# A change to a kernel

A Trainium2 kernel in Tile for eight cores. Each change is traced through the code before it is run; then its result is given, and at the end why.

## The inputs

From the reference program:

~~~python
D_MODEL = 1024
BATCH = 1
SEQ = 2048
DEPTH = 1
N_MEM = 256
HEAD_DIM = 64
SB_HEADS = 6
DSA_HEADS = 6
MEM_HEADS = 4
SB_W = SB_HEADS * HEAD_DIM
DSA_W = DSA_HEADS * HEAD_DIM
MEM_W = MEM_HEADS * HEAD_DIM
MIX_W = SB_W + DSA_W + MEM_W
KV_RANK = 128
IDX_HEADS = 8
IDX_DIM = 32
TOPK_MAX = 256
N_BUCKETS = 32
MAX_DISTANCE = 128
BLOCK_Q = 128
RMS_EPS = 1e-6
IN_SPLITS = (SB_W, SB_W, SB_W, SB_W,
             DSA_W, KV_RANK, DSA_W, IDX_HEADS * IDX_DIM, IDX_DIM, IDX_HEADS,
             MEM_W, MEM_W)
IN_COLS = sum(IN_SPLITS)
kernel_name = "hymba_sb_dsa_mem_hybrid"
_drawn_inputs = setup_float32
def setup_float32(seed: int = 0) -> dict:
    key = jax.random.key(0)
    ks = jax.random.split(key, 12)
    f32 = jnp.float32
    x = jax.random.normal(ks[0], (BATCH, SEQ, D_MODEL), f32)
    mem = jax.random.normal(ks[1], (BATCH, N_MEM, D_MODEL), f32)
    pre_norm_g = 1.0 + 0.05 * jax.random.normal(ks[2], (DEPTH, D_MODEL), f32)
    post_norm_g = 1.0 + 0.05 * jax.random.normal(ks[3], (DEPTH, D_MODEL), f32)
    w_in = jax.random.normal(ks[4], (DEPTH, D_MODEL, IN_COLS), f32) * D_MODEL ** -0.5
    w_uk = jax.random.normal(ks[5], (DEPTH, KV_RANK, DSA_HEADS, HEAD_DIM), f32) * KV_RANK ** -0.5
    w_uv = jax.random.normal(ks[6], (DEPTH, KV_RANK, DSA_HEADS, HEAD_DIM), f32) * KV_RANK ** -0.5
    kv_norm_g = 1.0 + 0.05 * jax.random.normal(ks[7], (DEPTH, KV_RANK), f32)
    w_mem_kv = jax.random.normal(ks[8], (DEPTH, D_MODEL, 2 * MEM_W), f32) * D_MODEL ** -0.5
    w_out = jax.random.normal(ks[9], (DEPTH, MIX_W, D_MODEL), f32) * MIX_W ** -0.5
    rel_bias = 0.5 * jax.random.normal(ks[10], (N_BUCKETS, DSA_HEADS), f32)
    return {"x": x, "mem": mem, "pre_norm_g": pre_norm_g, "post_norm_g": post_norm_g,
            "w_in": w_in, "w_uk": w_uk, "w_uv": w_uv, "kv_norm_g": kv_norm_g,
            "w_mem_kv": w_mem_kv, "w_out": w_out, "rel_bias": rel_bias}
def setup_float32(seed=0):
    import zlib
    import numpy as np
    out = dict(_drawn_inputs(seed))
    spreads = {}
    factors = {'kv_norm_g': 4.053}
    for name, (base, spread) in spreads.items():
        noise = np.random.default_rng([zlib.crc32(name.encode()), seed]).standard_normal(out[name].shape)
        drawn = base * np.exp(spread * noise) if base else spread * noise
        out[name] = __import__('jax').numpy.asarray(drawn.astype(out[name].dtype))
    for name, factor in factors.items():
        out[name] = (out[name] * factor).astype(out[name].dtype)
    return out
def setup_inputs():
    return {k: jnp.asarray(v).astype(jnp.bfloat16) for k, v in setup_float32(0).items()}
~~~

## The kernel

This version passes the check below. Parts that the changes do not touch are left out, as marked.

~~~python
import contextlib
import math
import numpy as np
import ml_dtypes
import concourse.bass as bass
import concourse.tile as tile
from concourse.libnrt import PhysicalAddress, get_dma_mask_from_physical, logical_to_physical_core_id
from concourse import mybir
from concourse.bass_isa import ReduceOp
from concourse.alu_op_type import AluOpType as A
AF = mybir.ActivationFunctionType
F32 = mybir.dt.float32
BF = mybir.dt.bfloat16
FH = mybir.dt.float16
FR = mybir.dt.float32r
PSUM = bass.MemoryType.PSUM
DRAM = bass.MemoryType.DRAM
ET = mybir.EngineType
D = 1024
S = 2048
NQ = 256
HD = 64
EPS = 1e-6
TOPK = 256
N_COARSE = 7
N_FINE = 10
F0 = 8
AHEAD_CARRY = 2
C_SBQ, C_SBK, C_SBV, C_SBG = 0, 384, 768, 1152
C_DQ, C_CKV, C_DG, C_IQ, C_IK, C_IW, C_MQ, C_MG = 1536, 1920, 2048, 2432, 2688, 2720, 2728, 2984
NCOL = 3240
def input_shard_spec():
    return {"w_mem_kv": (None, None, ("core_a", "core_b", "hbm"))}
def _bucket(n):
    n = np.maximum(n, 0)
    nf = np.maximum(n, 1).astype(np.float32)
    large = 16 + (np.log(nf / np.float32(16)) / np.float32(math.log(8.0)) * np.float32(16)).astype(np.int32)
    return np.where(n < 16, n, np.minimum(large, 31))
# ... lines 39 to 41 left out
    ident = np.eye(128, dtype=np.float32)
# ... lines 43 to 68 left out
def kernel(tc, ins, outs):
# ... lines 70 to 77 left out
    noff = [0]
    nn = [256 - 16 * j for j in range(16)]
    for j in range(16):
        noff.append(noff[-1] + nn[j])
    NT = noff[16]
    pid = nc.sync.partition_id()
    evs = [0]
    def evac(out_, in_, scale=None):
        evs[0] += 1
        if evs[0] % 2:
            if scale is None:
                return nc.vector.tensor_copy(out_, in_)
            else:
                return nc.vector.tensor_scalar(out_, in_, scale, None, A.mult)
        else:
            return nc.scalar.activation(out_, in_, AF.Copy, scale=1.0 if scale is None else scale)
    def held(on, f, *args, **kw):
        one = f(*args, **kw)
        for o in on if isinstance(on, list) else [on]:
            tc.add_manual_dep(one.ins, o.ins.name, mybir.DependencyInfo(
                mybir.DependencyClass.Sync, mybir.DependencyReason.DATA), reason="held")
        return one
    stack = contextlib.ExitStack()
    with stack:
        per = stack.enter_context(tc.tile_pool(name="per", bufs=1))
        tmp = stack.enter_context(tc.tile_pool(name="tmp", bufs=2))
        rl = stack.enter_context(tc.tile_pool(name="rl", bufs=8))
        ov = stack.enter_context(tc.tile_pool(name="ov", bufs=1))
        ps = stack.enter_context(tc.tile_pool(name="ps", bufs=1, space=PSUM))
        def bank(shape, dt, nm, b):
            return ps.tile(shape, dt, name=nm, offset=2048 * b)
        MSG = 768 + 256 + 256 + 256 + 128
        com = per.tile([128, 336], BF, name="com")
        core = per.tile([128, 1056], BF, name="core")
        Qa = per.tile([128, 6, 256], BF, name="Qa")
        msgall = per.tile([128, 8, MSG], BF, name="msgall")
        qlat = per.tile([128, 6, 256], BF, name="qlat")
        mqT = per.tile([128, 2, 256], BF, name="mqT")
        gate = per.tile([128, 8, 256], BF, name="gate")
        mix = per.tile([128, 8, 256], BF, name="mix")
        iq4 = per.tile([128, 4, 8, 16], FR, name="iq4")
        identh = per.tile([128, 128], FH, name="identh")
        Wall = per.tile([128, 16, 32], FH, name="Wall")
        Dt = per.tile([128, 6, 32], BF, name="Dt")
        ones = per.tile([128, 128], BF, name="ones")
        selg = per.tile([128, 4], BF, name="selg")
        qlatF = per.tile([128, 6, 256], BF, name="qlatF")
        Ex = per.tile([128, 6, 32], BF, name="Ex")
        safe = per.tile([128, 8], F32, name="safe")
        flag = per.tile([128, 1], mybir.dt.int32, name="flag")
        zer = per.tile([128, 512], BF, name="zer")
        wuv = per.tile([128, 6, 64], BF, name="wuv")
        rstd = per.tile([128, 4], F32, name="rstd")
        mhalf = per.tile([128, 1], F32, name="mhalf")
        kvg = per.tile([128, 2], F32, name="kvg")
        hl = per.tile([128, 1], F32, name="hl")
        preg = per.tile([128, 8], BF, name="preg")
        pregf = per.tile([128, 8], F32, name="pregf")
        kvgb = per.tile([128, 1], BF, name="kvgb")
        rb = per.tile([32, 6], BF, name="rb")
        rb31 = per.tile([32, 6], BF, name="rb31")
        rbd = per.tile([32, 6], BF, name="rbd")
        ss = per.tile([128, 4], F32, name="ss")
        css = per.tile([128, 2], F32, name="css")
        am = per.tile([128, 8], F32, name="am")
        ident, tri, selc = com[:, 0:128], com[:, 128:256], com[:, 256:272]
        Mq, sbm, sb01 = core[:, 0:1024], core[:, 1024:1040], core[:, 1040:1056]
        ejb = com[:, 288:336]
        o_ = [0]
        def place(nbytes):
            a = o_[0]
            o_[0] += (nbytes + 31) // 32 * 32
            return a
        O_WQ = place(32768)
        O_WK = place(14336)
        O_WI = place(4736)
        O_XKT = place(4096)
        O_XQ = place(4096)
        O_MEM = place(4096)
        O_MT = place(4096)
        O_WM = place(2048)
        O_MSG = place(3328)
        O_KT = place(1536)
        O_IK = place(1024)
        place(256)
        O_XQT = place(4096)
        O_WU = place(4096)
        O_KE = place(12288)
        O_KO = place(12288)
        O_IKA = place(8192)
        O_S = place(12288)
        O_SB = place(6144)
        O_J = place(6144)
        def ovt(shape, dt, nm, off):
            return ov.tile(shape, dt, name=nm, offset=off)
# ... lines 173 to 187 left out
        KE = ovt([128, 3, 2048], BF, "KE", O_KE)
        KO = ovt([128, 3, 2048], BF, "KO", O_KO)
        ikall = ovt([128, 8, 256], FR, "ikall", O_IKA)
        xk = ovt([128, 2, 1024], BF, "xk", O_S)
        jks = [ovt([128, 1024], BF, f"jk{i}", O_J + 2048 + 2048 * i) for i in range(2)]
        xns = [ovt([128, 1024], FH, f"xn{i}", O_S + 8192 + 2048 * i) for i in range(2)]
        wxk = ovt([128, 8, 128], BF, "wxk", O_S + 4096)
        wxw = ovt([128, 8, 128], BF, "wxw", O_S + 6144)
        x2 = ins["x"][0]
        wi = ins["w_in"][0].rearrange("(k p) c -> p k c", p=128)
        nc.sync.dma_start(xk[:], x2[bass.ds(pid * 256, 256), :].rearrange("(a p) d -> p a d", p=128))
        nc.sync.dma_start(com[:], com_d[:, :])
        xs = x2.rearrange("(i e) d -> i e d", e=8)
        nc.sync.dma_start(xq[:], xs[:, bass.ds(pid, 1), :].rearrange("(a p) e d -> p a (e d)", p=128))
        nc.sync.dma_start(preg[:], ins["pre_norm_g"][0].rearrange("(k p) -> p k", p=128),
                          allow_slow_non_contiguous=True)
        nc.sync.dma_start(wi_[:], wi[:, :, C_IQ:C_MQ])
        nc.sync.dma_start(KE[64:96, 0, :], carry_d[:, :])
        nc.sync.dma_start(rb[:], ins["rel_bias"][:, :])
        nc.sync.dma_start(rb31[:], ins["rel_bias"][31:32, :].partition_broadcast(32))
        oh = ovt([32, 32 * 128], BF, "oh", O_SB)
        nc.sync.dma_start(oh[:], oh_d[bass.ds(pid, 1), :, :].rearrange("a p c -> p (a c)"))
        nc.sync.dma_start(wk[:, :, 0:384], wi[:, :, C_SBK:C_SBV])
        nc.sync.dma_start(wk[:, :, 384:768], wi[:, :, C_SBV:C_SBG])
        nc.sync.dma_start(wk[:, :, 768:896], wi[:, :, C_CKV:C_DG])
        nc.sync.dma_start(memx[:], ins["mem"][0].rearrange("(a p) d -> p a d", p=128))
        nc.sync.dma_start(wm[:, :, 0, :], ins["w_mem_kv"][0].rearrange("(k p) c -> p k c", p=128))
        nc.vector.memset(mhalf[:], -0.5)
        nc.vector.memset(ones[:], 1.0)
        nc.vector.memset(zer[:], 0.0)
        nc.vector.memset(selg[:], 0.0)
        nc.vector.memset(selg[:, 0:1], 1.0 / 45.0)
        nc.vector.memset(selg[0:64, 1:2], 1.0 / 16.0)
        nc.vector.memset(selg[64:128, 2:3], 1.0 / 16.0)
        nc.vector.memset(selg[0:64, 3:4], 1.0 / 400.0)
        nc.vector.tensor_copy(identh[:], ident)
        nc.vector.memset(Wall[:].rearrange("p g m -> p (g m)").bitcast(F32), 0.0)
        nc.vector.memset(Qa[:].rearrange("p h q -> p (h q)").bitcast(F32), 0.0)
        nc.vector.tensor_copy(hl[:], com[:, 272:273])
        nc.vector.tensor_copy(pregf[:], preg[:])
        lastn = [None, None]
        def normT(src, i0, xt):
            for a in range(2):
                jk = jks[a]
                nc.scalar.activation(jk[:], src[:, a, :], AF.Square, accum_out=ss[:, i0 + a:i0 + a + 1])
                ms = tmp.tile([128, 1], F32, tag="ms", name="ms")
                nc.vector.tensor_scalar(ms[:], ss[:, i0 + a:i0 + a + 1], 1.0 / D, EPS, A.mult, A.add)
                lastn[0] = nc.gpsimd.tensor_tensor(rstd[:, i0 + a:i0 + a + 1], ms[:], mhalf[:, 0:1], A.pow)
                xn = xns[a]
                nc.vector.tensor_scalar(xn[:], src[:, a, :], rstd[:, i0 + a:i0 + a + 1], None, A.mult)
                pt = bank([128, 8, 128], FH, "pt", 2 + a)
                for k in range(8):
                    nc.tensor.transpose(pt[:, k, :], xn[:, k * 128:(k + 1) * 128], identh[:])
                lastn[1] = nc.vector.tensor_tensor(
                    xt[:, :, a * 128:(a + 1) * 128], pt[:],
                    pregf[:].unsqueeze(2).broadcast_to([128, 8, 128]), A.mult)
        pai = [0]
        pai_n = [2]
        def pa(early=0):
            pai[0] += 1
            b = (pai[0] % 2 if pai_n[0] == 2 else pai[0] % 3, (0, 1, 4, 5, 6, 7)[pai[0] % 6])[early]
            return bank([128, 512], F32, f"pa{pai[0]}", b)
        def nb3():
            pai[0] += 1
            return pai[0] % pai_n[0]
        def projT(xt, lhs, outp):
            for k in range(8):
                nc.tensor.matmul(outp, lhs(k), xt[:, k, :], start=(k == 0), stop=(k == 7))
        normT(xk, 0, xkT)
        nc.gpsimd.tensor_copy(wxk[:].rearrange("p k (c d) -> p k c d", c=4),
                              wi_[:, :, 256:288].unsqueeze(2).broadcast_to([128, 8, 4, 32]))
        pk = pa(True)
        projT(xkT, lambda k: wxk[:, k, :], pk[:, 0:256])
# ... lines 261 to 310 left out
        with tc.collective(replica_groups=groups,
# ... lines 312 to 323 left out
            def pin(one):
                return tc.keep_in_program_order(one)
# ... lines 326 to 330 left out
            def f_v(a, half):
# ... lines 332 to 342 left out
                ms = tmp.tile([128, 1], F32, tag="ms", name="ms")
                nc.vector.tensor_scalar(ms[:], css[:, a:a + 1], 1.0 / 128, EPS, A.mult, A.add)
                rs = tmp.tile([128, 1], F32, tag="rs", name="rs")
                nc.gpsimd.tensor_tensor(rs[:], ms[:], mhalf[:, 0:1], A.pow)
                nc.vector.tensor_scalar(mC[:, a, :], pk[:, 384:512], rs[:], None, A.mult)
            def f_sbq(t):
                pk = pa()
                for k in range(8):
                    pin(nc.tensor.matmul(pk[:, 0:256], wq[:, k, 128 * t:128 * t + 128], xqT[:, k, :],
                                         start=(k == 0), stop=(k == 7)))
                nc.vector.tensor_scalar(Qa[0:64, 2 * t, :], pk[0:64, 0:256], 0.125, None, A.mult)
                nc.scalar.activation(Qa[64:128, 2 * t + 1, :], pk[64:128, 0:256], AF.Copy, scale=0.125)
            def f_mt(a):
                pt = bank([128, 8, 128], BF, f"ptm{a}", nb3())
                for k in range(8):
                    pin(nc.tensor.transpose(pt[:, k, :], memx[:, a, k * 128:(k + 1) * 128], ident))
                nc.scalar.activation(mT[:, :, a * 128:(a + 1) * 128], pt[:], AF.Copy)
            def f_ct():
                pt = bank([128, 8, 128], BF, "ptc", nb3())
                for a in range(2):
                    pin(nc.tensor.transpose(pt[:, a, :], mC[:, a, :], ident))
                nc.vector.tensor_copy(mCT, pt[:, 0:2, :].rearrange("p a c -> p (a c)"))
            nc.gpsimd.tensor_copy(wm[:, :, 1, :], wm[:, :, 0, :])
            def f_mk():
                pk = pa()
                for k in range(8):
                    pin(nc.tensor.matmul(pk[:, 0:256], wm[:, k, :, :].rearrange("p a c -> p (a c)"), mT[:, k, :],
                                         start=(k == 0), stop=(k == 7)))
                evac(mMT, pk[:, 0:256])
            def f_mn():
                pk = pa()
                for a in range(2):
                    for k in range(8):
                        pin(nc.tensor.matmul(pk[:, a * 64:a * 64 + 64], mT[:, k, a * 128:(a + 1) * 128],
                                             wm[:, k, 0, :], start=(k == 0), stop=(k == 7)))
                evac(msg[:, 1536:1664], pk[:, 0:128])
# ... lines 379 to 393 left out
            def dots(b):
                ci, qt, kc, gb, gs = b
                rts = []
                for g, r, lim in gs:
# ... lines 398 to 403 left out
                    rt = rl.tile([128, 512], FH, tag="rt", name="rt")
# ... lines 405 to 451 left out
            n3 = cc.remote_dma_broadcast_einops(msgall[:], msg[:], remote_sem=s3, repeat="R p k -> S p R k")
            cc.wait_inc(s3, n3, acquire=[msgall[:]])
        def KQ(h):
            return (KE if h % 2 == 0 else KO), h // 2, 64 * (h % 2)
        def Vk(j, c0, c1):
            return msgall[:, j // 2, (j % 2) * 384 + c0:(j % 2) * 384 + c1]
        with tc.issue_after(last_sev[0].ins):
# ... lines 459 to 461 left out
        sm = per.tile([128, 64], F32, name="sm")
        sc = iter(range(64))
        def col():
            i = next(sc)
            return sm[:, i:i + 1]
        L = [1024, 2048]
# ... lines 468 to 470 left out
        for q in range(2):
# ... lines 472 to 475 left out
            nc.vector.memset(midf[q], 1.02)
        def step(q, src, m, width, last):
            nc.vector.tensor_scalar(junk[q][:], src, m, 0.0, A.is_ge, A.add, accum_out=cnt[q])
            nc.vector.tensor_scalar(stp[q], cnt[q], float(TOPK), 1.0 if last else 0.5, A.is_ge, A.subtract)
            return nc.vector.scalar_tensor_tensor(m, stp[q], width, m, A.mult, A.add)
        wid = per.tile([128, 2, N_COARSE], F32, name="wid")
# ... lines 482 to 491 left out
        def sharpen(q):
            return nc.scalar.activation(sh_t[q][:], s_t[q][:], AF.Relu, scale=rhw[q], bias=nb[q])
        def fine(q, it):
            return step(q, sh_t[q][:], midf[q], 0.5 ** it, it == N_FINE - 1)
        def pin(one):
            return tc.keep_in_program_order(one)
        groups_j = [[j] for j in range(8)] + [[8, 9], [10, 11, 12], [13, 14, 15]]
        SP = ovt([128, 6, NT], BF, "SP", O_WK)
        last_sp = []
        fill = []
        def add_proj(c0, done):
            st = {}
            def one(k):
                if k == 0:
                    st["pk"] = pa()
                pin(nc.tensor.matmul(st["pk"][:, 0:256], wq[:, k, c0:c0 + 128], xqT[:, k, :],
                                     start=(k == 0), stop=(k == 7)))
                if k == 7:
                    done(st["pk"])
            for k in range(8):
                fill.append(lambda k=k: one(k))
        dqs = {}
        def dq_done(t):
            def done(pk):
                dqs[t] = tmp.tile([128, 256], BF, tag=f"dq{t}", name="dq")
                nc.scalar.activation(dqs[t][:], pk[:, 0:256], AF.Copy)
            return done
        def wuk_t():
            pt = bank([128, 8, 128], BF, "ptu", nb3())
            for t in range(3):
                pin(nc.tensor.transpose(pt[:, t, :], wuk[:, t * 128:(t + 1) * 128], ident))
            nc.scalar.activation(wukT[:], pt[:, 0:3, :], AF.Copy)
        def ql(t):
            for e in range(2):
                pq = pa()
                pin(nc.tensor.matmul(pq[:, 0:256], wukT[64 * e:64 * e + 64, t, :], dqs[t][64 * e:64 * e + 64, :],
                                     start=True, stop=True))
                nc.scalar.activation(qlat[:, 2 * t + e, :], pq[:, 0:256], AF.Copy, scale=kvg[:, 1:2])
        def mq_done(t):
            return lambda pk: nc.scalar.activation(mqT[:, t, :], pk[:, 0:256], AF.Copy, scale=0.125)
        def g_done(t):
            return lambda pk: nc.scalar.activation(gate[:, t, :], pk[:, 0:256], AF.Copy)
# ... lines 534 to 541 left out
        def gate_proj(t):
            c0 = 384 + 128 * t if t < 3 else (1152 + 128 * (t - 3) if t < 6 else 1792 + 128 * (t - 6))
            add_proj(c0, g_done(t))
# ... lines 545 to 548 left out
        def bound_squares():
            nc.gpsimd.tensor_tensor(sqs[:, 0:1536], qlat[:].rearrange("p h q -> p (h q)"),
                                    qlat[:].rearrange("p h q -> p (h q)"), A.mult)
            nc.gpsimd.tensor_tensor(sqs[:, 1536:2048], mqT[:].rearrange("p h q -> p (h q)"),
                                    mqT[:].rearrange("p h q -> p (h q)"), A.mult)
            nc.gpsimd.tensor_tensor(sqs[0:64, 2048:3072].rearrange("p (h m) -> p h m", h=4),
                                    msgall[0:64, 0:4, 1280:1536], msgall[0:64, 0:4, 1280:1536], A.mult)
        def bound_sums():
# ... lines 557 to 563 left out
            bj = tmp.tile([128, 28], F32, tag="bj", name="bj")
            with tc.issue_after(last_f0[0].ins):
                nc.vector.tensor_scalar(bj[:], pb[:, 0:28], 1.0, 0.0, A.is_gt, A.add, accum_out=safe[:, 1:2])
            bad = tmp.tile([128, 1], BF, tag="bad", name="bad")
            nc.vector.scalar_tensor_tensor(bad[:], safe[:, 0:1], 4.0, safe[:, 1:2], A.is_gt, A.add)
            pg_[1] = bad
        def bound_flags():
            pb = pg_[0]
            pin(nc.tensor.matmul(pb[:, 64:65], ones[:], pg_[1][:], start=True, stop=True))
            nc.vector.tensor_scalar(safe[:, 2:3], pb[:, 64:65], 0.5, None, A.is_lt)
            last_flag[0] = nc.vector.tensor_scalar(flag[:], pb[:, 64:65], 0.5, None, A.is_gt)
# ... lines 575 to 583 left out
        def carry_sums(j0, j1):
            for j in range(j0, j1):
                n, o = nn[j], noff[j]
                for h in range(6):
                    c, s_ = pos[h]
                    pin(nc.tensor.matmul(pcs[h % 2][32 * c:32 * c + 32, s_, 16 * j:256], ejb[:, 16 - j:48 - j],
                                         SP[:, h, o:o + n], start=(c not in started), stop=False,
                                         skip_group_check=True, tile_position=(0, 32 * c)))
                    started.add(c)
        last_sh = [None]
        sh_at = {17: 0, 20: 1}
        for grp in groups_j:
            o, w = noff[grp[0]], sum(nn[j] for j in grp)
            for t in range(3):
                pz = bank([128, 2, 256], F32, f"pza{u}", 4 + u % 4)
                u += 1
                for e in range(2):
                    h = 2 * t + e
                    K, tt, r = KQ(h)
                    for j in grp:
                        x = noff[j] - o
                        pin(nc.tensor.matmul(pz[:, e, x:x + nn[j]], K[:, tt, j * 128:(j + 1) * 128],
                                             Qa[:, h, 16 * j:256], start=(e == 0 and j == grp[0]), stop=(e == 1),
                                             skip_group_check=True))
                with tc.issue_after(last_sh[0].ins) if last_sh[0] else contextlib.nullcontext():
                    last_sp.append(nc.scalar.activation(SP[:, 2 * t:2 * t + 2, o:o + w], pz[:, :, 0:w], AF.Softplus))
                if u in sh_at:
                    with tc.issue_after(last_sp[-1].ins):
                        last_sh[0] = sharpen(sh_at[u])
                    if sh_at[u] == 0:
# ... lines 614 to 617 left out
                if u == 29:
                    carry_sums(5, 10)
                while fill and len(fill) > nfill * (total - u) // total:
                    fill.pop(0)()
            for j in grp:
                oj = noff[j]
                last_mul[0] = nc.gpsimd.tensor_tensor(SP[:, :, oj:oj + 16], SP[:, :, oj:oj + 16],
                                        sb01.unsqueeze(1).broadcast_to([128, 6, 16]), A.mult)
        tc_after = contextlib.ExitStack()
        for one in last_sp[-4:]:
            tc_after.enter_context(tc.issue_after(one.ins))
        with tc_after:
            while fill:
                fill.pop(0)()
            pm_ = ovt([128, 2, 4, 256], BF, "pm_", O_S)
            rl2 = ovt([128, 2, 256], F32, "rl2", O_S + 4096)
            def mem_logits(m):
                pl = bank([128, 4, 256], F32, f"plm{m}", 4 + 2 * m)
                for h in range(4):
                    r = 64 * (h % 2)
                    pin(nc.tensor.matmul(pl[:, 2 * (h % 2) + h // 2, :],
                                         msgall[r:r + 64, h, 1280 + m * 128:1280 + m * 128 + 128],
                                         mqT[r:r + 64, h // 2, :], start=True, stop=True, skip_group_check=True))
                return nc.scalar.activation(pm_[:, m, :, :], pl[:], AF.Exp, scale=safe[:, 2:3])
            po2c = ovt([128, 2, 256], F32, "po2c", O_S + 6144)
            def mem_values():
                po2 = bank([128, 2, 256], F32, "po2", 2)
                ls2 = bank([128, 2, 256], F32, "ls2", 3)
                sto = set()
                for m in range(2):
                    for h in range(4):
                        e = h % 2
                        vv = msgall[:, 4 + h, 1536 + m * 64:1536 + m * 64 + 64]
                        pin(nc.tensor.matmul(po2[64 * e:64 * e + 64, h // 2, :], vv,
                                             pm_[:, m, 2 * (h % 2) + h // 2, :],
                                             start=(e not in sto), stop=False, skip_group_check=True))
                        pin(nc.tensor.matmul(ls2[64 * e:64 * e + 64, h // 2, :], ones[:, 0:64],
                                             pm_[:, m, 2 * (h % 2) + h // 2, :],
                                             start=(e not in sto), stop=False, skip_group_check=True))
                        sto.add(e)
                nc.scalar.activation(po2c[:], po2[:], AF.Copy)
                nc.scalar.activation(rl2[:], ls2[:], AF.Copy)
            for m in (1, 0):
                last_pm = mem_logits(m)
            with tc.issue_after(last_pm.ins):
                last_pm = nc.scalar.activation(Ex[:], Dt[:], AF.Exp, scale=safe[:, 2:3])
            carry_sums(10, 16)
            with tc.issue_after(last_mul[0].ins):
                nc.gpsimd.tensor_scalar(qlatF[:], qlat[:], safe[:, 2:3], None, A.mult)
            late = {}
            for t in (4, 5):
                add_proj(1152 + 128 * (t - 3), lambda pk, t=t: late.update({t: pk}))
            while fill:
                fill.pop(0)()
            with tc.issue_after(last_flag[0].ins):
                for it in range(F0, N_FINE):
                    fine(0, it)
                for it in range(AHEAD_CARRY):
                    last_s = fine(1, it)
            for h in (0, 1, 2, 3, 4, 5):
                c, s = pos[h]
                sl = slice(32 * c, 32 * c + 32)
                if h % 2:
                    with tc.issue_after(last_pm.ins):
                        last_th = nc.scalar.activation(Qa[sl, h, :], pcs[1][sl, s, :], AF.Copy)
                else:
# ... lines 684 to 740 left out
            def sb_values(j0, j1):
                for j in range(j0, j1):
                    n, o = nn[j], noff[j]
                    for t in range(3):
                        for e in range(2):
                            h = 2 * t + e
                            key = (t // 2, e)
                            pin(nc.tensor.matmul(po[64 * e:64 * e + 64, t, 16 * j:256], Vk(j, 64 * h, 64 * h + 64),
                                                 SP[:, h, o:o + n], start=(key not in stp_), stop=False,
                                                 skip_group_check=True))
                            stp_.add(key)
            PP = ovt([128, 6, NT], BF, "PP", O_WQ)
            def span(q, j):
                c0, c1 = max(16 * j, 128 * q), 128 * q + 128
                return c0 - 128 * q, slice(c0, c1), slice(noff[j] + c0 - 16 * j, noff[j] + c1 - 16 * j)
            pvs, lss, pys, stl = {}, {}, {}, {0: set(), 1: set()}
            EM = ovt([128, 16, 6, 32], BF, "EM", O_IKA)
            def masked(j):
                n, o = nn[j], noff[j]
                w = min(32, n)
                mk = maskT[:, j, 16 * j:256]
                nc.gpsimd.tensor_tensor(EM[:, j, :, 0:w], Ex[:, :, 0:w],
                                        mk[:, 0:w].unsqueeze(1).broadcast_to([128, 6, w]), A.mult)
                if n > w:
                    nc.vector.tensor_tensor(PP[:, :, o + w:o + n], PP[:, :, o + w:o + n],
                                            mk[:, w:n].unsqueeze(1).broadcast_to([128, 6, n - w]), A.mult)
                return nc.vector.tensor_tensor(PP[:, :, o:o + w], PP[:, :, o:o + w], EM[:, j, :, 0:w], A.mult)
            def values(q, j0, j1):
                if q not in pvs:
                    pvs[q] = bank([128, 6, 128], F32, f"pv{q}", 2 + 2 * q)
                for j in range(j0, j1):
                    x, cs, sl = span(q, j)
                    cN = msgall[:, j // 2, 768 + (j % 2) * 128:768 + (j % 2) * 128 + 128]
                    for h0, h1 in ((0, 4), (4, 6)):
                        pin(nc.tensor.matmul(pvs[q][:, h0:h1, x:128], cN, PP[:, h0:h1, sl], start=(j == 0),
                                             stop=(j == 8 * q + 7), skip_group_check=True))
            d_steps = {0: lambda: masks(0), 1: lambda: sb_values(0, 3), 2: lambda: masks(1),
                       3: lambda: sb_values(3, 6), 4: lambda: sb_values(6, 9), 5: lambda: sb_values(9, 12),
                       6: lambda: sb_values(12, 16), 7: lambda: values(0, 0, 3), 8: lambda: values(0, 3, 6),
                       9: lambda: values(0, 6, 8)}
            u = 0
            for gi, grp in enumerate(groups_j):
                o, w = noff[grp[0]], sum(nn[j] for j in grp)
                for i in range(3):
                    pl = bank([128, 2, 256], F32, f"pl{u}", 4 + u % 4)
                    u += 1
                    for j in grp:
                        x, n = noff[j] - o, nn[j]
                        cT = msgall[:, j // 2, 1024 + (j % 2) * 128:1024 + (j % 2) * 128 + 128]
                        pin(nc.tensor.matmul(pl[:, :, x:x + n], cT, qlatF[:, 2 * i:2 * i + 2, 16 * j:256],
                                             start=(j == grp[0]), stop=True, skip_group_check=True))
                    nc.scalar.activation(PP[:, 2 * i:2 * i + 2, o:o + w], pl[:, :, 0:w], AF.Exp)
                if gi in d_steps:
                    d_steps[gi]()
                if gi == 2:
                    for j in (0, 1, 2):
                        last_m = masked(j)
                elif gi > 2:
                    for j in grp:
                        last_m = masked(j)
            for t in range(3):
                nc.vector.scalar_tensor_tensor(mix[:, t, :], po[:, t, :], 0.5, gate[:, t, :], A.mult, A.mult)
            with tc.issue_after(last_m.ins):
                nc.vector.reciprocal(rl2[:], rl2[:])
                nc.vector.scalar_tensor_tensor(rl2[:], rl2[:], 0.5, gate[:, 6:8, :], A.mult, A.mult)
                nc.vector.tensor_tensor(mix[:, 6:8, :], po2c[:], rl2[:], A.mult)
            wo = ovt([128, 8, 1024], BF, "wo", O_MEM)
            nc.sync.dma_start(wo[:], ins["w_out"][0].rearrange("(k p) c -> p k c", p=128))
            postg = ovt([128, 1024], BF, "postg", O_WQ + 26112)
            nc.sync.dma_start(postg[:], ins["post_norm_g"][0:1, :].partition_broadcast(128))
            xq2 = ovt([128, 2, 1024], BF, "xq2", O_WQ + 28160)
            nc.sync.dma_start(xq2[:], xs[:, bass.ds(pid, 1), :].rearrange("(a p) e d -> p a (e d)", p=128))
            yb = ovt([128, 2, 1024], BF, "yb", O_SB)
            nc.gpsimd.tensor_scalar(postg[:], postg[:], 32.0, None, A.mult)
            T0, T1, T2, T3 = [ovt([128, 6, 256], F32, f"T{i}", O_KE + 6144 * i) for i in range(4)]
            pms = ovt([128, 2, 4, 256], BF, "pms", O_S)
            rls = ovt([128, 2, 256], F32, "rls", O_S + 4096)
            need = nc.values_load(flag[0:1, 0:1], engines=[ET.Pool, ET.PE, ET.DVE, ET.Activation], min_val=0, max_val=1)
            with tc.If(need != 0):
                fl4 = [t[:].rearrange("p h q -> p (h q)")[:, 0:1024] for t in (T0, T1, T2, T3)]
                for m in range(2):
                    pl = bank([128, 4, 256], F32, f"pls{m}", 4 + 2 * m)
                    for h in range(4):
                        r = 64 * (h % 2)
                        nc.tensor.matmul(pl[:, 2 * (h % 2) + h // 2, :],
                                         msgall[r:r + 64, h, 1280 + m * 128:1280 + m * 128 + 128],
                                         mqT[r:r + 64, h // 2, :], start=True, stop=True, skip_group_check=True)
                    nc.vector.tensor_copy(fl4[m], pl[:].rearrange("p h q -> p (h q)"))
                    nc.gpsimd.partition_all_reduce(fl4[2 + m], fl4[m], channels=128, reduce_op=ReduceOp.max)
                nc.vector.tensor_tensor(fl4[2], fl4[2], fl4[3], A.max)
                for m in range(2):
                    nc.vector.tensor_tensor(fl4[m], fl4[m], fl4[2], A.subtract)
                    nc.scalar.activation(pms[:, m, :, :].rearrange("p h q -> p (h q)"), fl4[m], AF.Exp)
                po2 = bank([128, 2, 256], F32, "po2s", 4)
                ls2 = bank([128, 2, 256], F32, "ls2s", 5)
                sto = set()
                for m in range(2):
                    for h in range(4):
                        e = h % 2
                        vv = msgall[:, 4 + h, 1536 + m * 64:1536 + m * 64 + 64]
                        for dst, lhs in ((po2, vv), (ls2, ones[:, 0:64])):
                            nc.tensor.matmul(dst[64 * e:64 * e + 64, h // 2, :], lhs,
                                             pms[:, m, 2 * (h % 2) + h // 2, :], start=(e not in sto), stop=False,
                                             skip_group_check=True)
                        sto.add(e)
                nc.vector.reciprocal(rls[:], ls2[:])
                nc.vector.scalar_tensor_tensor(rls[:], rls[:], 0.5, gate[:, 6:8, :], A.mult, A.mult)
                nc.vector.tensor_tensor(mix[:, 6:8, :], po2[:], rls[:], A.mult)
                def slow_logits(j):
                    n, nbw = nn[j], min(32, nn[j])
                    cT = msgall[:, j // 2, 1024 + (j % 2) * 128:1024 + (j % 2) * 128 + 128]
                    pls = []
                    for i in range(3):
                        pl = bank([128, 2, 256], F32, f"plx{i}", 4 + i)
                        nc.tensor.matmul(pl[:, :, 0:n], cT, qlat[:, 2 * i:2 * i + 2, 16 * j:256],
                                         start=True, stop=False, skip_group_check=True)
                        nc.tensor.matmul(pl[:, :, 0:nbw], ident, Dt[:, 2 * i:2 * i + 2, 0:nbw],
                                         start=False, stop=True, skip_group_check=True)
                        pls.append(pl)
                    return pls
                for j in range(16):
                    n, c0 = nn[j], 16 * j
                    lg = T0[:].rearrange("p h q -> p (h q)")[:, 0:6 * n].rearrange("p (h q) -> p h q", h=6)
                    mx = T1[:].rearrange("p h q -> p (h q)")[:, 0:6 * n].rearrange("p (h q) -> p h q", h=6)
                    mk = maskT[:, j, c0:256]
                    pls = slow_logits(j)
                    nc.vector.tensor_scalar(T3[:, 0, 0:n], mk, 1e30, 1e30, A.mult, A.subtract)
                    for i in range(3):
                        nc.vector.tensor_tensor(lg[:, 2 * i:2 * i + 2, :], pls[i][:, :, 0:n],
                                                mk.unsqueeze(1).broadcast_to([128, 2, n]), A.mult)
                    nc.vector.tensor_tensor(lg, lg, T3[:, 0:1, 0:n].broadcast_to([128, 6, n]), A.add)
                    nc.gpsimd.partition_all_reduce(mx if j else T2[:], lg, channels=128, reduce_op=ReduceOp.max)
                    if j:
                        nc.vector.tensor_tensor(T2[:, :, c0:256], T2[:, :, c0:256], mx, A.max)
                for j in range(16):
                    n, c0, o = nn[j], 16 * j, noff[j]
                    pls = slow_logits(j)
                    for i in range(3):
                        hs = slice(2 * i, 2 * i + 2)
                        nc.vector.tensor_tensor(T0[:, hs, 0:n], pls[i][:, :, 0:n], T2[:, hs, c0:256], A.subtract)
                    nc.vector.tensor_scalar(T0[:, :, 0:n], T0[:, :, 0:n], 0.0, None, A.min)
                    nc.scalar.activation(PP[:, :, o:o + n], T0[:, :, 0:n], AF.Exp)
                    nc.vector.tensor_tensor(PP[:, :, o:o + n], PP[:, :, o:o + n],
                                            maskT[:, j, c0:256].unsqueeze(1).broadcast_to([128, 6, n]), A.mult)
            def sums(q, j0, j1):
                if q not in lss:
                    lss[q] = bank([128, 3, 128], F32, f"lsum{q}", q)
                for j in range(j0, j1):
                    x, cs, sl = span(q, j)
                    for t in range(3):
                        for e in range(2):
                            pin(nc.tensor.matmul(lss[q][64 * e:64 * e + 64, t, x:128], ones[:, 0:64], PP[:, 2 * t + e, sl],
                                                 start=(e not in stl[q]), stop=False, skip_group_check=True))
                            stl[q].add(e)
            def project(q, ks):
                if q not in pys:
                    pys[q] = [bank([128, 512], F32, f"py{q}{c}", 6 + c) for c in range(2)]
                for c in range(2):
                    for k in ks:
                        pin(nc.tensor.matmul(pys[q][c][:], mix[:, k, 128 * q:128 * q + 128],
                                             wo[:, k, c * 512:(c + 1) * 512], start=(k == 0), stop=(k == 5)))
            def inverse(q):
                gl = ovt([128, 3, 128], F32, f"gl{q}", O_WK + 4096 * q)
                nc.vector.reciprocal(gl[:], lss[q][:])
                nc.vector.scalar_tensor_tensor(gl[:], gl[:], 0.5, gate[:, 3:6, 128 * q:128 * q + 128], A.mult, A.mult)
                return gl
            def up(q, gl):
                ol = ovt([128, 6, 128], BF, f"ol{q}", O_WK + 4096 * q + 2048)
                nc.scalar.activation(ol[:, 0:4, :], pvs[q][:, 0:4, :], AF.Copy)
                nc.vector.tensor_copy(ol[:, 4:6, :], pvs[q][:, 4:6, :])
                pd = bank([128, 3, 128], F32, f"pdo{q}", 2)
                for t in range(3):
                    for e in range(2):
                        pin(nc.tensor.matmul(pd[64 * e:64 * e + 64, t, :], wuv[:, 2 * t + e, :], ol[:, 2 * t + e, :],
                                             start=True, stop=True, skip_group_check=True))
                nc.vector.tensor_tensor(mix[:, 3:6, 128 * q:128 * q + 128], pd[:], gl[:], A.mult)
            def finish(q):
                jk = ovt([128, 1024], BF, f"jko{q}", O_J + 2048 * q)
                s1 = tmp.tile([128, 2], F32, tag="s1", name="s1")
                for c in range(2):
                    nc.scalar.activation(jk[:, 512 * c:512 * c + 512], pys[q][c][:], AF.Square,
                                         accum_out=s1[:, c:c + 1])
                s1b = tmp.tile([128, 1], F32, tag="s1b", name="s1b")
                nc.vector.scalar_tensor_tensor(s1b[:], s1[:, 0:1], EPS * D, s1[:, 1:2], A.add, A.add)
                s2 = tmp.tile([128, 1], F32, tag="rs", name="s2")
                nc.gpsimd.tensor_tensor(s2[:], s1b[:], mhalf[:, 0:1], A.pow)
                yf = ovt([128, 1024], F32, f"yf{q}", O_S + 4096 * q)
                for c in range(2):
                    cs = slice(512 * c, 512 * c + 512)
                    nc.vector.scalar_tensor_tensor(yf[:, cs], pys[q][c][:], s2[:], postg[:, cs], A.mult, A.mult)
                    eng = nc.gpsimd if c == 0 else nc.vector
                    eng.tensor_tensor(yb[:, q, cs], yf[:, cs], xq2[:, q, cs], A.add)
            def send(cc, q):
                for arm in tc.SwitchCoreId([ET.Pool], n=128):
                    rank = arm.logical % 8
                    phys = [logical_to_physical_core_id(arm.logical - rank + r, arm.node_id_4, trn_type="TRN2")
                            for r in range(8)]
                    to = PhysicalAddress.from_phys(phys[0])
                    cc.remote_dma(yall[:, q, rank, :], yb[:, q, :], remote_sem=cc.sems[q], pid=to.pnc,
                                  routing_id=to.rid, dma_engine_mask=get_dma_mask_from_physical(arm.pa.phys, phys[0]))
                    if rank == 0:
                        cc.wait_inc(cc.sems[q], sum(bin(get_dma_mask_from_physical(p, phys[0])).count("1")
                                                    for p in phys), acquire=[yall[:, q, :, :]])
            def store(q):
                with tc.If(pid == 0):
                    nc.sync.dma_start(out[0, q * 1024:(q + 1) * 1024, :].rearrange("(p r) d -> p r d", r=8),
                                      yall[:, q, :, :])
            yall = ovt([128, 2, 8, 1024], BF, "yall", O_KE)
            early, late_k = (0, 1, 2, 6, 7), (3, 4, 5)
            sums(0, 0, 8)
            gl0 = inverse(0)
            project(0, early)
            values(1, 0, 8)
            up(0, gl0)
            with tc.collective(replica_groups=groups, shared_outs=[yall[:]], sems=2) as cc:
                sums(1, 0, 8)
                project(0, late_k)
                finish(0)
                send(cc, 0)
                store(0)
                sums(1, 8, 16)
                gl1 = inverse(1)
                values(1, 8, 12)
                project(1, early)
                values(1, 12, 16)
                up(1, gl1)
                project(1, late_k)
# ... lines 968 to 971 left out
~~~

## The check

Each version is built for the chip and then run in the instruction-level simulator with its race detector on. The run must end, and the outputs must be finite and agree with the reference within bounds. A version can fail by a data race, a semaphore race, a deadlock, NaN or inf, wrong values, a read of memory that it has not written, or a refusal by the build. The simulator fills memory that was never written with NaN and refuses most reads of bytes that still belong to an earlier tile. Tile gives a tile its slot at its first write; tiles of one tag take their slots in the order in which the code first writes them, while other ready work may be reordered; a deadlock over slots is found when the kernel is built.

## Change 1, to the kernel above

~~~diff
--- before.py
+++ after.py
@@ -128,6 +128,8 @@
         zer = per.tile([128, 512], BF, name="zer")
         wuv = per.tile([128, 6, 64], BF, name="wuv")
         rstd = per.tile([128, 4], F32, name="rstd")
+        po2c = per.tile([128, 2, 256], F32, name="po2c")
+        rl2 = per.tile([128, 2, 256], F32, name="rl2")
         mhalf = per.tile([128, 1], F32, name="mhalf")
         kvg = per.tile([128, 2], F32, name="kvg")
         hl = per.tile([128, 1], F32, name="hl")
@@ -216,7 +218,7 @@
         nc.vector.memset(ones[:], 1.0)
         nc.vector.memset(zer[:], 0.0)
         nc.vector.memset(selg[:], 0.0)
-        nc.vector.memset(selg[:, 0:1], 1.0 / 45.0)
+        nc.vector.memset(selg[:, 0:1], 45.0)
         nc.vector.memset(selg[0:64, 1:2], 1.0 / 16.0)
         nc.vector.memset(selg[64:128, 2:3], 1.0 / 16.0)
         nc.vector.memset(selg[0:64, 3:4], 1.0 / 400.0)
@@ -630,7 +632,6 @@
             while fill:
                 fill.pop(0)()
             pm_ = ovt([128, 2, 4, 256], BF, "pm_", O_S)
-            rl2 = ovt([128, 2, 256], F32, "rl2", O_S + 4096)
             def mem_logits(m):
                 pl = bank([128, 4, 256], F32, f"plm{m}", 4 + 2 * m)
                 for h in range(4):
@@ -639,7 +640,6 @@
                                          msgall[r:r + 64, h, 1280 + m * 128:1280 + m * 128 + 128],
                                          mqT[r:r + 64, h // 2, :], start=True, stop=True, skip_group_check=True))
                 return nc.scalar.activation(pm_[:, m, :, :], pl[:], AF.Exp, scale=safe[:, 2:3])
-            po2c = ovt([128, 2, 256], F32, "po2c", O_S + 6144)
             def mem_values():
                 po2 = bank([128, 2, 256], F32, "po2", 2)
                 ls2 = bank([128, 2, 256], F32, "ls2", 3)
@@ -800,10 +800,6 @@
                         last_m = masked(j)
             for t in range(3):
                 nc.vector.scalar_tensor_tensor(mix[:, t, :], po[:, t, :], 0.5, gate[:, t, :], A.mult, A.mult)
-            with tc.issue_after(last_m.ins):
-                nc.vector.reciprocal(rl2[:], rl2[:])
-                nc.vector.scalar_tensor_tensor(rl2[:], rl2[:], 0.5, gate[:, 6:8, :], A.mult, A.mult)
-                nc.vector.tensor_tensor(mix[:, 6:8, :], po2c[:], rl2[:], A.mult)
             wo = ovt([128, 8, 1024], BF, "wo", O_MEM)
             nc.sync.dma_start(wo[:], ins["w_out"][0].rearrange("(k p) c -> p k c", p=128))
             postg = ovt([128, 1024], BF, "postg", O_WQ + 26112)
@@ -812,10 +808,10 @@
             nc.sync.dma_start(xq2[:], xs[:, bass.ds(pid, 1), :].rearrange("(a p) e d -> p a (e d)", p=128))
             yb = ovt([128, 2, 1024], BF, "yb", O_SB)
             nc.gpsimd.tensor_scalar(postg[:], postg[:], 32.0, None, A.mult)
-            T0, T1, T2, T3 = [ovt([128, 6, 256], F32, f"T{i}", O_KE + 6144 * i) for i in range(4)]
-            pms = ovt([128, 2, 4, 256], BF, "pms", O_S)
-            rls = ovt([128, 2, 256], F32, "rls", O_S + 4096)
-            need = nc.values_load(flag[0:1, 0:1], engines=[ET.Pool, ET.PE, ET.DVE, ET.Activation], min_val=0, max_val=1)
+            T0, T1, T2, T3 = [ovt([128, 6, 256], F32, f"T{i}", O_WK + 6144 * i) for i in range(4)]
+            pms = ovt([128, 2, 4, 256], BF, "pms", O_J)
+            U = ovt([128, 16, 6, 256], BF, "U", O_KE)
+            need = nc.values_load(flag[0:1, 0:1], engines=[ET.Pool, ET.PE, ET.DVE, ET.Activation, ET.SP], min_val=0, max_val=1)
             with tc.If(need != 0):
                 fl4 = [t[:].rearrange("p h q -> p (h q)")[:, 0:1024] for t in (T0, T1, T2, T3)]
                 for m in range(2):
@@ -843,45 +839,51 @@
                                              pms[:, m, 2 * (h % 2) + h // 2, :], start=(e not in sto), stop=False,
                                              skip_group_check=True)
                         sto.add(e)
-                nc.vector.reciprocal(rls[:], ls2[:])
-                nc.vector.scalar_tensor_tensor(rls[:], rls[:], 0.5, gate[:, 6:8, :], A.mult, A.mult)
-                nc.vector.tensor_tensor(mix[:, 6:8, :], po2[:], rls[:], A.mult)
-                def slow_logits(j):
-                    n, nbw = nn[j], min(32, nn[j])
-                    cT = msgall[:, j // 2, 1024 + (j % 2) * 128:1024 + (j % 2) * 128 + 128]
-                    pls = []
+                nc.vector.tensor_copy(po2c[:], po2[:])
+                nc.vector.tensor_copy(rl2[:], ls2[:])
+                nc.vector.memset(T2[:], -1e30)
+                nc.vector.memset(maskT[:, 8:16, 0:128], 0.0)
+                plx = [bank([128, 2, 256], F32, f"plx{i}", 4 + i) for i in range(3)]
+                def slow_logits(jj, a, last):
+                    cT = msgall[:, jj, 1024 + a * 128:1024 + a * 128 + 128] if last else \
+                        msgall[:, bass.ds(jj, 1), 1024 + a * 128:1024 + a * 128 + 128].rearrange("p o k -> p (o k)")
+                    w = 16 if last and a else 32
+                    c0 = jj * 32 + 16 * a
                     for i in range(3):
-                        pl = bank([128, 2, 256], F32, f"plx{i}", 4 + i)
-                        nc.tensor.matmul(pl[:, :, 0:n], cT, qlat[:, 2 * i:2 * i + 2, 16 * j:256],
-                                         start=True, stop=False, skip_group_check=True)
-                        nc.tensor.matmul(pl[:, :, 0:nbw], ident, Dt[:, 2 * i:2 * i + 2, 0:nbw],
-                                         start=False, stop=True, skip_group_check=True)
-                        pls.append(pl)
-                    return pls
+                        nc.tensor.matmul(plx[i][:], cT, qlat[:, 2 * i:2 * i + 2, :], start=True, stop=False,
+                                         skip_group_check=True)
+                        nc.tensor.matmul(plx[i][:, :, c0:c0 + w] if last else plx[i][:, :, bass.ds(c0, w)], ident,
+                                         Dt[:, 2 * i:2 * i + 2, 0:w], start=False, stop=True, skip_group_check=True)
+                def maxima(jj, a, last=False):
+                    mk = maskT[:, 2 * jj + a, :] if last else \
+                        maskT[:, bass.ds(2 * jj + a, 1), :].rearrange("p o q -> p (o q)")
+                    slow_logits(jj, a, last)
+                    nc.vector.tensor_scalar(T3[:, 0, :], mk, 1e30, 1e30, A.mult, A.subtract)
+                    for i in range(3):
+                        nc.vector.tensor_tensor(T0[:, 2 * i:2 * i + 2, :], plx[i][:],
+                                                mk.unsqueeze(1).broadcast_to([128, 2, 256]), A.mult)
+                    nc.vector.tensor_tensor(T0[:], T0[:], T3[:, 0:1, :].broadcast_to([128, 6, 256]), A.add)
+                    nc.gpsimd.partition_all_reduce(T1[:], T0[:], channels=128, reduce_op=ReduceOp.max)
+                    nc.vector.tensor_tensor(T2[:], T2[:], T1[:], A.max)
+                def weights(jj, a, last=False):
+                    slow_logits(jj, a, last)
+                    for i in range(3):
+                        nc.vector.tensor_tensor(T0[:, 2 * i:2 * i + 2, :], plx[i][:], T2[:, 2 * i:2 * i + 2, :],
+                                                A.subtract)
+                    nc.vector.tensor_scalar(T0[:], T0[:], 0.0, None, A.min)
+                    dst = U[:, 2 * jj + a, :, :] if last else \
+                        U[:, bass.ds(2 * jj + a, 1), :, :].rearrange("p o h q -> p (o h) q")
+                    nc.scalar.activation(dst, T0[:], AF.Exp)
+                for part in (maxima, weights):
+                    with tc.For_i(0, 7) as jj:
+                        for a in range(2):
+                            part(jj, a)
+                    for a in range(2):
+                        part(7, a, True)
                 for j in range(16):
-                    n, c0 = nn[j], 16 * j
-                    lg = T0[:].rearrange("p h q -> p (h q)")[:, 0:6 * n].rearrange("p (h q) -> p h q", h=6)
-                    mx = T1[:].rearrange("p h q -> p (h q)")[:, 0:6 * n].rearrange("p (h q) -> p h q", h=6)
-                    mk = maskT[:, j, c0:256]
-                    pls = slow_logits(j)
-                    nc.vector.tensor_scalar(T3[:, 0, 0:n], mk, 1e30, 1e30, A.mult, A.subtract)
-                    for i in range(3):
-                        nc.vector.tensor_tensor(lg[:, 2 * i:2 * i + 2, :], pls[i][:, :, 0:n],
-                                                mk.unsqueeze(1).broadcast_to([128, 2, n]), A.mult)
-                    nc.vector.tensor_tensor(lg, lg, T3[:, 0:1, 0:n].broadcast_to([128, 6, n]), A.add)
-                    nc.gpsimd.partition_all_reduce(mx if j else T2[:], lg, channels=128, reduce_op=ReduceOp.max)
-                    if j:
-                        nc.vector.tensor_tensor(T2[:, :, c0:256], T2[:, :, c0:256], mx, A.max)
-                for j in range(16):
-                    n, c0, o = nn[j], 16 * j, noff[j]
-                    pls = slow_logits(j)
-                    for i in range(3):
-                        hs = slice(2 * i, 2 * i + 2)
-                        nc.vector.tensor_tensor(T0[:, hs, 0:n], pls[i][:, :, 0:n], T2[:, hs, c0:256], A.subtract)
-                    nc.vector.tensor_scalar(T0[:, :, 0:n], T0[:, :, 0:n], 0.0, None, A.min)
-                    nc.scalar.activation(PP[:, :, o:o + n], T0[:, :, 0:n], AF.Exp)
-                    nc.vector.tensor_tensor(PP[:, :, o:o + n], PP[:, :, o:o + n],
-                                            maskT[:, j, c0:256].unsqueeze(1).broadcast_to([128, 6, n]), A.mult)
+                    nc.vector.tensor_tensor(PP[:, :, noff[j]:noff[j + 1]], U[:, j, :, 16 * j:256],
+                                            maskT[:, j, 16 * j:256].unsqueeze(1).broadcast_to([128, 6, nn[j]]), A.mult)
+                values(0, 0, 8)
             def sums(q, j0, j1):
                 if q not in lss:
                     lss[q] = bank([128, 3, 128], F32, f"lsum{q}", q)
@@ -945,6 +947,9 @@
                 with tc.If(pid == 0):
                     nc.sync.dma_start(out[0, q * 1024:(q + 1) * 1024, :].rearrange("(p r) d -> p r d", r=8),
                                       yall[:, q, :, :])
+            nc.vector.reciprocal(rl2[:], rl2[:])
+            nc.vector.scalar_tensor_tensor(rl2[:], rl2[:], 0.5, gate[:, 6:8, :], A.mult, A.mult)
+            nc.vector.tensor_tensor(mix[:, 6:8, :], po2c[:], rl2[:], A.mult)
             yall = ovt([128, 2, 8, 1024], BF, "yall", O_KE)
             early, late_k = (0, 1, 2, 6, 7), (3, 4, 5)
             sums(0, 0, 8)
~~~

### Trace

1. Hunks in order.
 - `per` gains `po2c` and `rl2`, each [128,2,256] F32 (2048 bytes per partition). Their `ovt` versions at O_S+6144 and O_S+4096 go.
 - `selg[:, 0:1]` becomes 45.0 instead of 1/45.
 - The reciprocal/gate/mix block for `mix[:, 6:8, :]` moves from before the `If` to after it.
 - `T0..T3` move to O_WK and `pms` to O_J. `U` [128,16,6,256] BF appears at O_KE, and `rls` goes. ET.SP joins `values_load`.
 - The slow path copies `po2`, `ls2` to `po2c`, `rl2`. It clears `T2` and `maskT[:, 8:16, 0:128]`, and takes `plx` in banks 4, 5, 6.
 - `maxima` and `weights` run in `For_i(0, 7)` plus a static tail, PP is filled from U, and `values(0, 0, 8)` is repeated.

2. Which path runs after the new `selg`? `bound_sums` is partly left out. The printed line counts `pb[:, 0:28]` with `is_gt` 1.0 into `safe[:,1:2]`, and `bound_flags` sums this over partitions into `flag`. If column 0 weights the query squares, it rises by 45·45 = 2025, so the flag is very probably 1 on every core. Then `safe[:,2:3]` is 0, the fast logits become 0 and their exponentials 1, which is finite. The `If` must supply the answer, so the slow path is traced as live code.

3. Space, in bytes per partition.
 - Visible `per`: com 672, core 2112, Qa 3072, msgall 8·1664·2 = 26624, qlat 3072, mqT 1024, gate 4096, mix 4096, iq4 2048, identh 256, Wall 1024, Dt 384, ones 256, qlatF 3072, Ex 384, zer 1024, wuv 768. That is 53984.
 - Sixteen small tiles at 32 add 512, and sm with wid add 320, giving 54816.
 - `place` ends at 141952. `rl` is 8·1024 = 8192. Visible `tmp` is 2·1824 = 3648.
 - The sum is 208608, and 212704 with the two new tiles.
 - By the Trainium skill's SBUF page about 208 KiB, or about 212,800 bytes, is usable after the descriptor scratch.
 The visible total fits with about 100 bytes left. Tiles in the unprinted lines cannot be added, so this stays a real but unproved risk.

4. Overlaps of the moved tiles, with O_WQ = 0.
 - O_WK = 32768, so T0..T3 span 32768–57344. PP is 6·2176·2 = 26112 and spans 0–26112. postg and xq2 end at 32256. wo starts at O_MEM = 60032. None meets T.
 - SP spans 32768–58880. Its readers, `sb_values`, precede the `If`, so T follows by tile release. gl and ol come later.
 - U starts at 84608 and takes 49152, so it ends at 133760. It covers the KE, KO, IKA and S regions and the first 4096 of O_SB.
 - yb is exactly 129664–133760, but its first write is in `finish`, after U's last read. The tile call before U gives it no slot. yf and yall also come later, and EM and pm_ are finished.
 - pms is at 135808–139904, where jko is written later.
 Is maskT hit? Its declaration is not printed. SP, PP, wo and the working tiles live beside it, which leaves 76416–84608 (O_XQT and O_WU) as a plausible home of exactly 8192 bytes. This is not settled by a printed line.

5. Slow memory heads. The logits use banks 4–5 and 6–7, then `po2s` is in bank 4 and `ls2s` in bank 5. `nc.vector.tensor_copy(po2c[:], po2[:])` and the rl2 copy have one PSUM input each, which is legal. The fast values were written by `mem_values`. After the `If` one of the two versions stands, and `nc.vector.reciprocal(rl2[:], rl2[:])` comes after both and before `project(0, early)` reads mix 6 and 7. Each path divides once, and removing the earlier block avoids a second reciprocal.

6. Loops by hand.
 - jj=0, a=0: cT is msgall[:,0,1024:1152] and c0 = 0, w = 32.
 - jj=3, a=1: j = 7, c0 = 112, bias on 112–144.
 - jj=6, a=1: j = 13, c0 = 208, end 240.
 - Static tail: jj=7, a=0 has c0 = 224, w = 32, end 256; a=1 has c0 = 240, w = 16, end 256.
 Each c0 equals 16j, the column where the old code put the band. The wide matmul writes 2·256 = 512 fp32, one bank, with start=True. The band follows with start=False on the same bank, so its bits are set and it adds, as the Trainium skill's PSUM page states.

7. Does the full-width mask read unwritten bytes? Before, only columns 16j onward were read. Now all 256 are, for j = 0..15. `memset(maskT[:, 8:16, 0:128], 0.0)` covers the half that query block 0 (L = 1024 keys, j 0..7) does not own. The rest is written by `masks(0)` and `masks(1)`, whose body is left out; with transposes of whole 128-column blocks it is complete. A stray 1 below 16j would only raise the subtracted maximum, since the final PP product reads `16 * j:256`.

8. Maximum and weights. T2 starts at -1e30. A masked entry becomes 0 + (0 − 1e30), a kept one logit + 0. T0 and T1 are wholly rewritten each trip, and T3[:,0,:] is rewritten before its read. The difference is clamped by `A.min` 0, so Exp is at most 1. U index 2jj+a gives 0..13 from the loop and 14, 15 from the tail, so all 16 exist before PP reads them. PP widths are nn[j] = 256−16j on both sides. The values are right.

9. Order across trips: PE writes plx while VectorE may still read it? Within a trip Tile tracks plx0..2 and holds the next start=True behind the readers. At the back edge a drain and an all-engine barrier stand. That barrier involves SP, and the `If` now loads `need` on ET.SP too, so all five engines branch alike. With the former four-engine list SP would have been outside the block, so the addition closes a hang.

10. plx and U are first written inside a loop, and `pin` is used inside the `If` by `values`. Their earlier slot holders are all outside, and every release precedes the block in program order. No printed cycle arises. How the builder treats such first writes is not shown.

11. `values(0, 0, 8)` reuses pvs[0] in banks 2–3. j = 0 restarts both groups, h 0–4 in bank 2 and h 4–6 in bank 3, over x = 0. Trips up to j = 7 add from x = 112. No read of pvs[0] occurs before `up(0, gl0)`, so the stale fast-path sums are replaced. The old slow path lacked this and would have kept them.

12. Weighing. No certain fault appears on the printed lines. The nearest is space, about 100 bytes by the visible total, followed by the builder's handling of dynamic slices and slots in the nested loop. The riskiest new access is the whole-row maskT read, closed by the memset of rows 8–16. The forecast is a pass, with a build refusal as the main alternative.

Verdict before the run: it passes the check (chance of passing: 62 in 100).

### Result

The version passed the check.

## Why change 1 passed

A near version read memory that it had not written, or went out of bounds:

~~~text
concourse.bass_interp.WorkerFailure: Worker process crashed during simulation: 1 (exit code 1), 2 (exit code 1), 3 (exit code 1), 4 (exit code 1), 5 (exit code 1), 6 (exit code 1), 7 (exit code 1), 8 (exit code 1)
Worker 1 raised RuntimeError: Attempt to read data for sbuf tensor maskT_1414 (id: 133) accessed memory that's potentially conflicting with
- wuk_158 (line 174, id: 53)
(The other workers' errors are in this exception's `raised`, and on stderr.)
~~~

From that version to this one:

~~~diff
--- before.py
+++ after.py
@@ -843,4 +843,5 @@
                 nc.vector.tensor_copy(rl2[:], ls2[:])
                 nc.vector.memset(T2[:], -1e30)
+                nc.vector.memset(maskT[:, 8:16, 0:128], 0.0)
                 plx = [bank([128, 2, 256], F32, f"plx{i}", 4 + i) for i in range(3)]
                 def slow_logits(jj, a, last):
~~~

The place that could most easily break is the whole-row mask read. The old slow path read `maskT[:, j, c0:256]` with `c0 = 16 * j`, so for j = 8 to 15 it never touched columns 0 to 127. The new `maxima` reads the full 256 columns, through `maskT[:, bass.ds(2 * jj + a, 1), :]` in the loop and `maskT[:, 2 * jj + a, :]` in the tail.

The near version fails on exactly that buffer: a read of `maskT_1414` meets bytes that conflict with `wuk_158`, an earlier tile at overlapping bytes. The two versions differ only by `nc.vector.memset(maskT[:, 8:16, 0:128], 0.0)`. So the mask's producers, whose body is left out, leave at least part of that block unwritten, and the memset makes it maskT's own. The deciding rule is the check's: most reads of bytes that still belong to an earlier tile are refused, and this read is one of them.

Zero is also the right value. `nc.vector.tensor_scalar(T3[:, 0, :], mk, 1e30, 1e30, A.mult, A.subtract)` turns it into -1e30, so keys beyond a query's range drop out of the maximum. In the written blocks PP takes only `16 * j:256`, but the maximum in `T2` also takes the columns below 16j. A stray 1 there could raise the amount subtracted for that query in every block. The producers are left out, so only the pass shows that no harm came of it.

The old slow path was protected by its `c0:256` slice.

On a chip. No chip run of this version is shown, and a pass in the simulator leaves that open.

The trace in hindsight. The forecast was right. Step 7 decided it: the memset covers the half that query block 0 does not own, which the near version's message bears out.

Step 9 claims too much in "the addition closes a hang". The old block held no loop, so its four-engine load says nothing about a back edge inside the `If`, and no run shown leaves ET.SP out of the new one. That all five engines now load `need` is what the changed line says.

Step 3's recount holds for the tiles printed: 54816 + 141952 + 8192 + 3648 + 4096 = 212704, which is about 100 below the roughly 212,800 usable. The pass settles that the unseen tiles fit, and also the slot doubt of step 10.

Step 4's place for maskT was a guess, and the flag's value in step 2 rested on the left-out `bound_sums`.

To carry over. When a slice with a moving start is widened to a whole row so that a loop can index it at run time, check who writes the newly read columns before the first read.
